# A change to a kernel

A Trainium2 kernel in raw Bass. Each change is traced through the code before it is run; then its result is given, and at the end why.

## The inputs

From the reference program:

~~~python
D_MODEL = 1024
BATCH = 1
SEQ = 256
DEPTH = 2
N_HEADS = 8
HEAD_DIM = 64
ATTN_WIDTH = N_HEADS * HEAD_DIM
ROT_DIM = HEAD_DIM // 4
ROPE_THETA = 500000.0
MOBA_BLOCK = 256
MOBA_TOPK = 3
Q_CHUNK = 32
CONV_WIDTH = D_MODEL // 2
CONV_KERNEL = 31
D_FF = 4 * D_MODEL
IN_COLS = 3 * ATTN_WIDTH + 2 * CONV_WIDTH + 2 * D_MODEL
DN_ALPHA = (2 * DEPTH) ** 0.25
DN_BETA = (8 * DEPTH) ** -0.25
ADA_SCALE = 0.1
LN_EPS = 1e-5
NEG_INF = -1e30
BLOCK = 128
A_HEADS = 8
A_PATTERNS = ((128, 1), (512, 4), (2048, 16))
A_WIDTH = A_HEADS * HEAD_DIM
B_HEADS = 4
B_QK_DIM = HEAD_DIM
B_V_DIM = 2 * HEAD_DIM
B_WIDTH = B_HEADS * B_V_DIM
C_HEADS = 8
C_Q_RANK = 768
C_KV_RANK = 256
C_NOPE = 64
C_ROPE = 32
C_V = 64
C_WIDTH = C_HEADS * C_V
ROPE_THETA_2 = 10000.0
REL_BUCKETS = 32
REL_MAX_DIST = 2048
IN_SIZES = (A_WIDTH, A_WIDTH, A_WIDTH,
            2 * B_HEADS * B_QK_DIM, 2 * B_HEADS * B_QK_DIM, B_WIDTH,
            C_Q_RANK, C_KV_RANK, C_ROPE)
N_BRANCH = 3
EPS = 1e-6
def setup_inputs(seed=0):
    out = dict(first_inputs(seed))
    for name, value in second_inputs(seed + 1).items():
        if name != "x":
            out[name + "_2"] = value
    return out
def setup_inputs(seed=0):
    import zlib
    import numpy as np
    out = dict(_drawn_inputs(seed))
    spreads = {}
    factors = {'conv_dw_b': 3.523,
     'conv_ln_g': 8.0,
     'conv_ln_b': 8.0,
     'lambda_q2_2': 3.32,
     'mla_q_norm_g_2': 8.0,
     'mla_kv_norm_g_2': 3.379}
    for name, (base, spread) in spreads.items():
        noise = np.random.default_rng([zlib.crc32(name.encode()), seed]).standard_normal(out[name].shape)
        drawn = base * np.exp(spread * noise) if base else spread * noise
        out[name] = __import__('jax').numpy.asarray(drawn.astype(out[name].dtype))
    for name, factor in factors.items():
        out[name] = (out[name] * factor).astype(out[name].dtype)
    return out
~~~

## The kernel

This version passes the check below. Parts that the changes do not touch are left out, as marked.

~~~python
from contextlib import ExitStack
import concourse.bass as bass
import numpy as np
from concourse import mybir
F32 = mybir.dt.float32
F32R = mybir.dt.float32r
I32 = mybir.dt.int32
ALU = mybir.AluOpType
ACT = mybir.ActivationFunctionType
AX = mybir.AxisListType.X
P = 128
SEQ = 256
TOKS = SEQ // P
D = 1024
DC = D // P
LAYERS = 2
NT = 512
KG = 2
RING = 4
HEADS, HD = 8, 64
AW = HEADS * HD
# ... lines 22 to 33 left out
TRI = 3 * P
# ... lines 35 to 40 left out
HT = 256
BUCKETS, AH, BH = 32, 8, 4
# ... lines 43 to 62 left out
def settle(eng, passed):
    eng.sem_inc(passed, 1)
class Weights:
    def __init__(self, nc, ctx, tag, dmas, before=None, groups=0, tiles=0):
        sb = lambda n, dt: ctx.enter_context(nc.sbuf_tensor(n, [P, RING, KG * NT], dt))
# ... lines 68 to 75 stand in the diff
        else:
            self.raw, self.hi, self.lo = before.raw, before.hi, before.lo
            self.hi_done, self.lo_done, self.used = before.hi_done, before.lo_done, before.used
            self.tile0_done = before.tile0_done
        self.raw_in = [sem(f"w_raw_in{s}_{tag}") for s in range(RING)]
        self.dmas, self.groups, self.tiles = dmas, groups, tiles
    def load(self, sp, pos, *parts):
        s = pos.slot(RING)
        assert len(parts) == self.dmas
        sp.wait_ge(self.lo_done, pos.count(1 + self.groups))
        for place, src in parts:
            sp.dma_start(place(self.raw[:, s, :]), src).then_inc(self.raw_in[s], 16)
    def split_hi(self, act, pos, cols=KG * NT):
        s = pos.slot(RING)
        act.wait_ge(self.raw_in[s], pos.over(RING).count(1, 16 * self.dmas))
        act.wait_ge(self.used, pos.count(1 + self.groups))
        act.copy(self.hi[:, s, 0:cols], self.raw[:, s, 0:cols]).then_inc(self.hi_done, 1)
    def split_lo(self, dve, pos, cols=KG * NT):
# ... lines 94 to 97 left out
    def part(self, pe, pos, lhs, k0, width, chunks, tok, out, first, last, tile_end=True):
# ... lines 99 to 102 left out
        for c in range(chunks):
# ... lines 104 to 109 left out
            mm = pe.matmul(out, a_lo, w_hi, start=False, stop=last and c == chunks - 1)
# ... lines 111 to 115 left out
    def part_in_turn(self, pe, pos, lhs, k0, width, tok, out, first, last, hi_taken, lo_taken):
# ... lines 117 to 131 left out
        for c in range(KG):
            mm = pe.matmul(out, a_lo[c], w_hi[c], start=False, stop=last and c == KG - 1)
# ... lines 134 to 137 left out
    def multiply(self, pe, pos, lhs, k0, width, chunks, outs, first, last, tile_end=True,
                 vacant=None, between=None):
        for tok, out in enumerate(outs):
            if vacant:
                vacant(tok)
            self.part(pe, pos, lhs, k0, width, chunks, tok, out, first, last, tile_end)
            if between and tok == 0:
                between()
# ... lines 146 to 149 left out
        for tok, out in enumerate(outs):
# ... lines 151 to 160 left out
    def columns(self, pe, pos, rhs, k0, outs, first, last, vacant=None):
# ... lines 162 to 188 left out
class Turns:
    def __init__(self, nc, ctx, ident, before=None, turns=0, splits=0):
        sem = lambda n: ctx.enter_context(nc.semaphore(n))
# ... lines 192 to 197 left out
        self.ident, self.turns, self.splits = ident, turns, splits
    def turn(self, pe, pos, parts):
        b = pos.slot(2)
        pe.wait_ge(self.free[b], pos.over(2).count(1 + self.turns // 2))
        for rows, cols, src in parts:
            k = src.shape[0]
            if k == P:
                t = pe.transpose(self.bank[b][0:rows, cols], src, self.ident)
            else:
                t = pe.matmul(self.bank[b][0:rows, cols], src, self.ident[0:k, 0:k], start=True, stop=True)
        t.then_inc(self.full, 1)
    def awake(self, pe, pos, n):
        b = pos.slot(2)
        pe.wait_ge(self.free[b], pos.over(2).count(1 + self.turns // 2))
        for _ in range(n):
            pe.matmul(self.bank[b][:, 0:SEQ], self.ident, self.ident.unsqueeze(1).to_broadcast([P, 2, P]), start=True, stop=True)
    def halved(self, eng, split):
        eng.wait_ge(self.hi, split.count(1 + self.splits))
    def taken(self, eng, pos):
        eng.wait_ge(self.free[pos.slot(2)], pos.over(2).count(2 + self.turns // 2))
    def take(self, act, pos, out, rows=P, cols=NT, scale=1.0, view=None):
        b = pos.slot(2)
        act.wait_ge(self.full, pos.count(1 + self.turns))
        src = self.bank[b][0:rows, 0:cols]
        return act.activation(out, view(src) if view else src, ACT.Copy, scale=scale).then_inc(self.free[b], 1)
    def take_hi(self, act, pos, out, cols=NT, scale=1.0, view=None):
# ... lines 224 to 226 left out
        act.activation(out, view(src) if view else src, ACT.Copy, scale=scale).then_inc(self.hi, 1)
    def take_lo(self, dve, pos, split, out, hi, cols=NT, scale=1.0, view=None):
# ... lines 229 to 233 left out
class Heads:
    def __init__(self, nc, ctx, sems, tag, score_banks, turn_banks, mask=None):
        sb = lambda n, s: ctx.enter_context(nc.sbuf_tensor(f"{n}_{tag}", s, F32))
        sem = lambda n: sems.enter_context(nc.semaphore(f"{n}_{tag}"))
# ... lines 238 to 247 left out
        self.S, self.T = score_banks, turn_banks
# ... lines 249 to 303 left out
    def turn(self, pe, n, h, ident):
        if h == 0:
            pe.wait_ge(self.out_done, n.count(1))
        pe.wait_ge(self.p_ready, twice(n, h).count(1))
        for b in range(3):
            t = pe.transpose(self.T[h][:, b * P:(b + 1) * P], self.p[h][:, b * P:(b + 1) * P], ident)
        t.then_inc(self.pT_full, 1)
    def take(self, act, n, h):
        act.wait_ge(self.pT_full, twice(n, h).count(1))
        act.copy(self.pT[h][:, :], self.T[h][:, 0:TRI]).then_inc(self.pT_ready, 1)
    def mix(self, pe, n, rows=None):
# ... lines 315 to 317 left out
        for h in range(2):
# ... lines 319 to 321 left out
            mm = pe.matmul(o[:, P:SEQ], v[:, 1, :], self.pT[h][:, SEQ:TRI], start=False, stop=True)
# ... lines 323 to 340 left out
T_IN, T_FF = IN1 // NT, FF1 // NT
Q0, K0, V0, A0, G0 = (n * AW for n in range(5))
GA0 = 5 * AW
# ... lines 344 to 346 left out
G1 = G_IN + 2 * G_HALF + G_SQ + T_FF * 8
N_TILES = T_IN + 2 + 2 + 2 + T_FF
IN_ORDER = [A0 // NT, G0 // NT, Q0 // NT, K0 // NT, V0 // NT] + list(range(5, T_IN))
IN_A, IN_G, IN_Q, IN_K, IN_V = range(5)
PARTS = 3 * 32 + 1
# ... lines 352 to 354 left out
F_U, F_W, F_PAIR = 0, 5, 6
# ... lines 356 to 361 left out
F_H = F_U2 + 4
F_ALL = F_H + 2
S_U, S_CONV, S_M, S_U2, S_H = 0, 4, 6, 10, 14
S_ALL = S_H + 2
# ... lines 366 to 373 stand in the diff
        sem = lambda n: sems.enter_context(nc.semaphore(n))
        ident = T.ident
        masks = sb("masks", [P, 2, P], F32R)
        H = Heads(nc, ctx, sems, "a", acc[0:2], acc[2:4], (masks[:, 0, :], masks[:, 1, :]))
        uT = (sb("uT_hi", [P, DC, SEQ], F32R), sb("uT_lo", [P, DC, SEQ], F32R))
        aT = (sb("aT_hi", [P, 4, SEQ], F32R), sb("aT_lo", [P, 4, SEQ], F32R))
        cT = tuple(part[:, 4:8, :] for part in uT)
        proj = sb("proj", [P, TOKS, IN1])
        u_rows, y_rows = proj[:, :, 0:D], proj[:, :, 0:D]
        u2_rows, tmp_rows = proj[:, :, D:2 * D], proj[:, :, 2 * D:2 * D + NT]
        conv_tok, conv_sig = proj[:, :, A0:A0 + CW], proj[:, :, G0:G0 + CW]
        r_rows, h_rows = proj[:, :, 2 * D + NT:3 * D], proj[:, :, 3 * D:3 * D + NT]
# ... lines 386 to 398 stand in the diff
        conv_wT = sb("conv_wT", [P, 4, CONV_K + 1])
        glu_rows = sb("glu_rows", [P, TOKS, P])
# ... lines 401 to 407 stand in the diff
        ang, turns_k = sb("ang", [P, 2, TOKS, RH]), sb("turns_k", [P, 2, TOKS, RH])
# ... lines 409 to 412 left out
        mod2 = ada_rest[:, 1:3, :].rearrange("p v n -> p (v n)")
# ... lines 414 to 427 stand in the diff
        glu_staged, roped = sem("glu_staged"), sem("roped")
        conv_done, conv_mv, conv_rstd = sem("conv_done"), sem("conv_mv"), sem("conv_rstd")
        conv_y, conv_tanh, conv_ready = sem("conv_y"), sem("conv_tanh"), sem("conv_ready")
        merged, h_ready, mask_ready = sem("merged"), sem("h_ready"), sem("mask_ready")
# ... lines 432 to 438 stand in the diff
            return Pos(const, (r, per))
# ... lines 440 to 443 left out
        def sync(sp):
            def ada_chunks(l, k, chunks, cols):
                return dr["w_ada"][slice(l, l + 1), :, cols].rearrange("a (p k) n -> p (a k) n", p=P)[:, k:k + chunks, :]
# ... lines 447 to 451 left out
            def ada_bias(n, l, cols, place):
                sp.wait_ge(ada_summed, n.count(2))
                sp.dma_start(place, dr["b_ada"][slice(l, l + 1), cols]).then_inc(ada_b_in, 16)
            def weights(pos, src, rows, col):
# ... lines 456 to 468 stand in the diff
                def in_tile(t, pos):
                    for g in range(4):
                        weights(pos + g, w_in, g * KG * P, bass.ds(t * NT, NT) if not isinstance(t, int)
                                else slice(t * NT, (t + 1) * NT))
                def half_bias(m):
                    ada_bias(layer(l, m, SUMS), l, slice(2 * D + m * NT, 2 * D + m * NT + NT), part_rows[P - 1:P, :])
                def half_rows(m):
# ... lines 476 to 490 stand in the diff
                    in_tile(IN_ORDER[t], layer(l, 4 * t, G1))
# ... lines 492 to 543 left out
        def gpsimd(pool):
# ... lines 545 to 550 left out
            for l in range(LAYERS):
# ... lines 552 to 554 left out
                pool.dma_start(conv_rows[0:CONV_K, :], dr["conv_dw_w"][ls].rearrange("a k c -> (a k) c")).then_inc(vec_in, 16)
                pool.dma_start(conv_rows[CONV_K:CONV_K + 1, :], dr["conv_dw_b"][ls, :]).then_inc(vec_in, 16)
                for n, name in enumerate(("conv_ln_g", "conv_ln_b")):
                    pool.dma_start(cln_vec[:, n, :], dr[name][ls, :].to_broadcast([P, CW])).then_inc(vec_in, 16)
# ... lines 559 to 562 left out
                for n, name in enumerate(("ln_mix_g", "ln_mix_b")):
                    pool.dma_start(ln_vec[:, n, :], dr[name][ls, :].to_broadcast([P, D])).then_inc(vec_in, 16)
                for m in range(2):
                    if m == 1:
                        pool.wait_ge(x_normed, layer(l, 0, 1).count(1))
                        settle(pool, passed)
                        for n, name in enumerate(("ln_ffn_g", "ln_ffn_b")):
                            pool.dma_start(ln_vec[:, n, :], dr[name][ls, :].to_broadcast([P, D])).then_inc(vec_in, 16)
                    for tok in range(TOKS):
                        norm_rstd(layer(l, 2 * m + tok, 2 * TOKS).count(1), ln_stats, ln_rstd, tok)
        def scalar(act):
# ... lines 574 to 583 stand in the diff
                act.wait_ge(ada_summed, n.count(3))
                for h, bank in enumerate(banks):
# ... lines 586 to 618 stand in the diff
                        take_u_hi(n)
# ... lines 620 to 635 stand in the diff
                for n in range(2):
                    T.take(act, layer(l, F_W + n, F_ALL), conv_wT[:, 2 * n:2 * n + 2, :], cols=2 * (CONV_K + 1),
# ... lines 638 to 705 left out
                def hidden(f, tile, last_group, fill, before, after, sums=None):
# ... lines 707 to 726 left out
                    else:
                        W.wait_used(act, before + 3)
                        for b in range(2):
                            act.wait_ge(prod_free[b], tile.count(2))
# ... lines 731 to 738 left out
                ada_take(layer(l, SUMS - 1 if l < LAYERS - 1 else HALVES, SUMS), ada_rest[:, 3, :], prod)
        def vector(dve):
# ... lines 741 to 754 stand in the diff
                dve.drain()
                dve.bn_aggr(mv[:, tok, :], stats[:, tok, 0:parts, :].rearrange("p a s -> p (a s)")).then_inc(done, 1)
            def normed(out, rows, tok, g, b):
                dve.scalar_tensor_tensor(out, rows, mv[:, tok, 0:1], g, ALU.subtract, ALU.mult)
# ... lines 759 to 764 stand in the diff
            dve.memset(part_rows[:, :], 0.0)
            dve.drain().then_inc(part_zero, 1)
# ... lines 767 to 769 left out
            dve.scalar_tensor_tensor(c_act[:, :], c_act[:, :], 1.0, c_col[:, :], ALU.add, ALU.mult)
            dve.drain()
# ... lines 772 to 781 stand in the diff
            for f in range(2):
# ... lines 783 to 795 left out
            dve.drain()
# ... lines 797 to 809 stand in the diff
                              view=lambda s: s.rearrange("p (c t) -> p c t", c=4))
                def next_u(tok, h):
                    cols = slice(h * NT, (h + 1) * NT)
# ... lines 813 to 849 stand in the diff
                    last_residual(1, 0)
# ... lines 851 to 864 left out
                def gated(c):
                    if c == 0:
                        for tok in range(TOKS):
                            dve.wait_ge(prod_free[tok], layer(l, IN_G, N_TILES).count(2))
# ... lines 869 to 897 left out
                def steps(n):
                    nonlocal step_n
                    while n > 0:
                        c, k = divmod(step_n, CONV_K)
# ... lines 902 to 910 stand in the diff
                gated(0)
# ... lines 912 to 919 left out
                for tok in range(TOKS):
                    dve.wait_ge(prod_free[tok], layer(l, IN_K, N_TILES).count(2))
# ... lines 922 to 1148 left out
        def tensor(pe):
            def vacated(tile_n):
                return lambda tok: pe.wait_ge(prod_free[tok], tile_n.count(1))
            def tile(pos, tile_n, lhs, k0, groups, outs):
                for g in range(groups):
                    W.multiply(pe, pos + g, lhs, k0 + KG * g, NT, KG, outs, g == 0, g == groups - 1,
                               vacant=vacated(tile_n) if g == 0 else None)
            def sum_rows(banks, rows, last=False):
                for h, bank in enumerate(banks):
                    mm = pe.matmul(bank[:, :], ones[:, :], rows[:, h * NT:(h + 1) * NT], start=True, stop=last)
                if last:
                    mm.then_inc(ada_summed, 1)
            def rows_turn(pos, rows, chunk0):
                T.turn(pe, pos, [(P, slice(c * P, (c + 1) * P), rows[:, (chunk0 + c) * P:(chunk0 + c + 1) * P])
                                 for c in range(4)])
# ... lines 1164 to 1197 stand in the diff
                                                            for tok in range(TOKS)])
                def gated_turn(c):
                    pe.wait_ge(glu_staged, layer(l, c, PAIRS).count(1))
                    T.turn(pe, layer(l, F_GLU[c], F_ALL), [(P, slice(tok * P, (tok + 1) * P), glu_rows[:, tok, :]) for tok in range(TOKS)])
                def mod_rows(m):
                    for i in range(4):
# ... lines 1204 to 1215 stand in the diff
                def conv_w_turns():
                    pe.wait_ge(vec_in, layer(l, 4, 8).count(0, 16))
                    for n in range(2):
                        T.turn(pe, layer(l, F_W + n, F_ALL),
                               [(P, slice(c * (CONV_K + 1), (c + 1) * (CONV_K + 1)),
# ... lines 1221 to 1230 stand in the diff
                mod_sum(0, acc[2])
# ... lines 1232 to 1279 left out
                early, late = [b[:, :] for b in acc[0:2]], [b[:, :] for b in acc[2:4]]
# ... lines 1281 to 1414 left out
class BiasRows:
    def __init__(self, nc, ctx, dr, scratch):
        sem = lambda n: ctx.enter_context(nc.semaphore(n))
        self.dr, self.scratch = dr, scratch
        self.tables_in, self.summed, self.copied, self.in_dram = (
            sem(n) for n in ("bias_tables_in", "bias_summed", "bias_copied", "bias_in_dram"))
    def lay(self, cols):
        self.buckets = cols[0:BUCKETS + 2, 0:REL]
        self.rows = cols[0:AH + BH, REL:2 * REL]
        self.table = cols[0:BUCKETS + 2, 2 * REL:2 * REL + AH + BH]
    def load(self, sp):
        for place, src in ((self.buckets, self.dr["bias_rows"]), (self.table[0:BUCKETS, :], self.dr["rel_bias_table_2"]),
                           (self.table[BUCKETS:BUCKETS + 2, :], self.dr["bias_kinds"])):
            sp.dma_start(place, src).then_inc(self.tables_in, 16)
    def multiply(self, pe, bank):
        pe.wait_ge(self.tables_in, 48)
        pe.matmul(bank[0:AH + BH, 0:REL], self.table, self.buckets, start=True, stop=True).then_inc(self.summed, 1)
    def copy(self, act, bank):
        act.wait_ge(self.summed, 1)
        act.copy(self.rows, bank[0:AH + BH, 0:REL]).then_inc(self.copied, 1)
# ... lines 1435 to 1437 left out
def second_block(nc, sems, dr, out, scratch, bias_rows, x_res, W, T, prod, acc, prod_free, mix_g, mix_in, x_sq, x_squares, x_rstd,
                 hide, small):
    ctx = ExitStack()
    with ctx:
        sb = lambda n, s, dt=F32: ctx.enter_context(nc.sbuf_tensor(n, s, dt))
        sem = lambda n: sems.enter_context(nc.semaphore(n))
        ident = T.ident
        H = Heads(nc, ctx, sems, "b", acc[0:2], acc[2:4])
        uT = (sb("hT_hi", [P, DC, SEQ], F32R), sb("hT_lo", [P, DC, SEQ], F32R))
# ... lines 1447 to 1449 left out
        proj = sb("proj_b", [P, TOKS, IN2])
# ... lines 1451 to 1456 left out
        bias = sb("bias", [P, AH + BH, TRI])
# ... lines 1458 to 1474 left out
        consts_in, bias_in, bias_turned, bias_out = (sem(n) for n in ("consts_in_b", "bias_in", "bias_turned", "bias_out"))
# ... lines 1476 to 1485 left out
        scaled, out_done = sem("x_scaled"), sem("out_done")
# ... lines 1487 to 1491 left out
        def layer(r, const, per):
            return Pos(const, (r, per))
# ... lines 1494 to 1513 left out
                def in_tile(t, pos):
                    for g in range(4):
                        rows(pos + g, ws["w_in"], g * KG * P, bass.ds(t * IN2_W, IN2_W), IN2_W)
# ... lines 1517 to 1618 left out
            def split(pos, n, cols=KG * NT):
                for g in range(n):
                    W.split_hi(act, pos + g, cols)
            def take_tile(tile, last_group, outs, cols, banks):
                for tok, out in enumerate(outs):
                    W.wait_tile(act, tok, tile, last_group)
                    act.copy(out, banks[tok][:, 0:cols]).then_inc(prod_free[tok], 1)
# ... lines 1626 to 1828 left out
            def split(pos, n, cols=KG * NT):
                for g in range(n):
                    W.split_lo(dve, pos + g, cols)
# ... lines 1832 to 2133 left out
            def vacated(tile_n):
                return lambda tok: taken_tiles(pe, tok, tile_n, 1)
            def tile(pos, tile_n, lhs, k0, groups, width=NT):
                for g in range(groups):
                    W.multiply(pe, pos + g, lhs, k0 + KG * g, width, KG, outs(width), g == 0, g == groups - 1,
                               vacant=vacated(tile_n) if g == 0 else None)
# ... lines 2140 to 2361 left out
def program(nc, dr, out, scratch):
    with ExitStack() as ctx:
        sb = lambda n, s, dt=F32: ctx.enter_context(nc.sbuf_tensor(n, s, dt))
# ... lines 2365 to 2371 stand in the diff
        prod, acc = [bank(f"prod{t}") for t in range(TOKS)], [bank(f"acc{n}") for n in range(4)]
        prod_free = [ctx.enter_context(nc.semaphore(f"prod_free{t}")) for t in range(TOKS)]
        first_W = Weights(nc, ctx, "a", 1)
        second_W = Weights(nc, ctx, "b", 2, first_W, GROUPS1, TILES1)
# ... lines 2376 to 2385 stand in the diff
                dve.memset(ones[:, :], 1.0)
                for n, value in enumerate((LN_EPS, RMS_EPS, -0.5, 0.5)):
# ... lines 2388 to 2394 stand in the diff
            @block.sync
# ... lines 2396 to 2421 left out
    rows = np.zeros((BUCKETS + 2, REL), np.float32)
    rows[bucket[past], np.arange(REL)[past]] = -1.0
    rows[BUCKETS] = np.where(patterns > 0, -np.log(np.maximum(patterns, 1)), BIG)
# ... lines 2425 to 2441 left out
def kernel(**inputs):
# ... lines 2443 to 2445 left out
    arrays, dr = {}, {}
    for name, value in {**inputs, **shape_constants()}.items():
        a = np.ascontiguousarray(value)
        arrays[f"in_{name}_dram"] = a
        dr[name] = nc.dram_tensor(f"in_{name}_dram", a.shape, mybir.dt.from_np(a.dtype), kind="ExternalInput").ap()
# ... lines 2451 to 2455 left out
~~~

## The check

Each version is built for the chip and then run in the instruction-level simulator with its race detector on. The run must end, and the outputs must be finite and agree with the reference within bounds. A version can fail by a data race, a semaphore race, a deadlock, NaN or inf, wrong values, a read of memory that it has not written, or a refusal by the build. The simulator fills memory that was never written with NaN and refuses most reads of bytes that still belong to an earlier tile.

## Change 1, to the kernel above

~~~diff
--- before.py
+++ after.py
@@ -68,8 +68,6 @@
         sem = lambda n: ctx.enter_context(nc.semaphore(n))
         if before is None:
             self.raw = sb("w_raw", F32)
-            with ExitStack() as spare:
-                self.spare = spare.enter_context(nc.sbuf_tensor("w_spare", [P, 2 * RING, KG * NT], F32))
             self.hi, self.lo = sb("w_hi", F32R), sb("w_lo", F32R)
             self.hi_done, self.lo_done, self.used = sem("w_hi_done"), sem("w_lo_done"), sem("w_used")
             self.tile0_done = sem("tile0_done")
@@ -366,8 +364,8 @@
 TWO_PI_PARTS = (6.28125, 0.0019340515136718750, 1.2556659146e-06)
 MAGIC = 12582912.0
 PI_BELOW = 3.1415925
-def first_block(nc, sems, dr, x_res, W, T, prod, acc, prod_free, mix_g, mix_in, hide, ones, small, load_constants, consts_in,
-                bias_rows):
+def first_block(nc, sems, dr, x_res, W, T, prod, acc, prod_free, mix_g, mix_in, hide, ones, small, load_ident, load_x, load_hide,
+                ident_in, x_in, hide_in, bias_rows):
     ctx = ExitStack()
     with ctx:
         sb = lambda n, s, dt=F32: ctx.enter_context(nc.sbuf_tensor(n, s, dt))
@@ -386,13 +384,15 @@
         ada_raw = sb("ada_raw", [P, 4, D])
         ada_acc = proj[:, 0, 0:D]
         gate2_raw = [proj[:, slot, GC0:GC0 + D] for slot in range(2)]
-        first_b = proj[0:1, 1, 2 * D:4 * D]
+        xT = proj[:, 1, GA0:GA0 + DC * SEQ].rearrange("p (c t) -> p c t", c=DC)
+        u_part = proj[:, 0, 0:KG * SEQ].rearrange("p (c t) -> p c t", c=KG)
+        b_rows = proj[0:2 * DC, 1, 0:P]
         bias_rows.lay(proj[:, 0, D:2 * D])
         ada_b = sb("ada_b", [P, D])
         ada_first = sb("ada_first", [P, 2, D])
         ada_rest = sb("ada_rest", [P, 4, D])
-        first_acc = ada_first[:, 0, :]
-        first_raw = [W.spare[:, s, :] for s in range(2 * RING)] + [part[:, s, :] for part in (ada_raw, ada_rest) for s in range(4)]
+        head_raw = (ada_raw, ada_rest)
+        b_cols, head_mod = sb("b_cols", [P, 2, DC]), sb("head_mod", [P, 4, 2, KG])
         ln_vec = sb("ln_vec", [P, 2, D])
         cln_vec = ln_vec[:, 0, :].rearrange("p (n c) -> p n c", n=2)
         conv_rows = proj[0:CONV_K + 1, 0, GC0:GC0 + CW]
@@ -401,7 +401,7 @@
         hpad = sb("hpad", [P, 2, CONV_K - 1 + SEQ])
         conv_acc = [[sb(f"conv_acc{n}_{part}", [P, SEQ]) for part in range(2)] for n in range(2)]
         part_rows, pick = sb("part_rows", [P, NT]), sb("pick", [P, P])
-        c_wide = sb("c_wide", [P, DC, P])
+        c_wide = sb("c_wide", [P, DC, 32])
         c_col, c_act = sb("c_col", [P, DC]), sb("c_act", [P, DC])
         pos_i, pos_f = sb("pos_i", [P, TOKS], I32), sb("pos_f", [P, TOKS])
         freq = sb("freq", [P, RH])
@@ -414,14 +414,16 @@
         eps, half_neg = small[:, 0, 0:1], small[:, 2, 0:1]
         ada_in = [sem(f"ada_in{s}") for s in range(4)]
         ada_used = [sem(f"ada_used{s}") for s in range(2)]
-        first_b_in, ada_b_in = sem("first_b_in"), sem("ada_b_in")
+        ada_b_in = sem("ada_b_in")
         ada_b_zero, first_zero, next_b_in, next_done = (sem(n) for n in ("ada_b_zero", "first_zero", "next_b_in", "next_done"))
         gate2_in, gate2_used = [sem(f"gate2_in{slot}") for slot in range(2)], sem("gate2_used")
         passed = sem("passed")
         ada_summed, ada_taken = sem("ada_summed"), sem("ada_taken")
         part_taken, pick_in, part_zero = sem("part_taken"), sem("pick_in"), sem("part_zero")
-        first_ada_in = [sem(f"first_ada_in{i}") for i in range(2 * DC)]
-        first_acc_done, first_used = sem("first_acc_done"), sem("first_used")
+        head_in = [[sem(f"head_in{b}{i}") for i in range(4)] for b in range(2)]
+        head_summed, head_taken, head_cols_done = sem("head_summed"), sem("head_taken"), sem("head_cols_done")
+        b_in, b_turned, b_taken = sem("b_in"), sem("b_turned"), sem("b_taken")
+        head_mod_done, head_hi, head_u = sem("head_mod_done"), sem("head_hi"), sem("head_u")
         first_in, freq_in, c_tanh, c_ready = sem("first_in"), sem("freq_in"), sem("c_tanh"), sem("c_ready")
         ang_ready, trig_ready = sem("ang_ready"), sem("trig_ready")
         vec_in, u_ready, u2_ready = sem("vec_in"), sem("u_ready"), sem("u2_ready")
@@ -432,7 +434,6 @@
         down0_done = sem("down0_done")
         squared, hidden_hi, hidden_lo = sem("squared"), sem("hidden_hi"), sem("hidden_lo")
         ln_stats, ln_rstd, x_normed, x_ready = sem("ln_stats"), sem("ln_rstd"), sem("x_normed"), sem("x_ready")
-        FIRST = [(v, k) for k in range(6) for v in (1, 0)] + [(1, 6), (1, 7), (0, 6), (0, 7)]
         HALVES = 2 + PAIRS
         SUMS, FILLS, BIASES = HALVES + 3, 4 * HALVES + 2 * DC, HALVES + 1
         def layer(r, const, per):
@@ -456,13 +457,15 @@
                 W.load(sp, pos, (lambda place: place.rearrange("p (c n) -> p c n", c=KG),
                                  src[:, rows if not isinstance(rows, int) else slice(rows, rows + KG * P), col]
                                  .rearrange("a (c p) n -> p (a c) n", p=P)))
-            for i, (v, k) in enumerate(FIRST):
-                if i == 8:
-                    bias_rows.load(sp)
-                if i == 12:
-                    load_constants(sp)
-                sp.dma_start(first_raw[i], ada_chunks(0, k, 1, slice(v * D, (v + 1) * D)).rearrange("p a n -> p (a n)"))\
-                  .then_inc(first_ada_in[i], 16)
+            def head_chunks(g):
+                if g >= 2:
+                    sp.wait_ge(head_summed, g - 1)
+                for h in range(2):
+                    place = head_raw[g % 2][:, 2 * h:2 * h + 2, :].rearrange("p s (k v n) -> p (s k) v n", k=2, v=2)
+                    for v in range(2):
+                        at = v * D + g * KG * P
+                        sp.dma_start(place[:, :, v, :], ada_chunks(0, 4 * h, 4, slice(at, at + KG * P))).then_inc(head_in[g % 2][2 * h + v], 16)
+            load_ident(sp)
             for l in range(LAYERS):
                 ls = slice(l, l + 1)
                 w_in, w_up, w_down = dr["w_in"][ls], dr["w_up"][ls], dr["w_down"][ls]
@@ -476,15 +479,22 @@
                     for i in range(4):
                         ada_fill(layer(l, 4 * m + i, FILLS), layer(l, 2 * m + i // 2, FILLS // 2), l, 2 * i, 2,
                                  slice(2 * D + m * NT, 2 * D + m * NT + NT), NT)
-                in_tile(IN_ORDER[0], layer(l, 0, G1))
                 if l == 0:
+                    for g in range(4):
+                        head_chunks(g)
+                        if g == 0:
+                            load_x(sp)
+                            sp.dma_start(pick[:, :], dr["pick"]).then_inc(pick_in, 16)
+                            bias_rows.load(sp)
+                        for t in range(2):
+                            weights(layer(l, 2 * g + t, G1), w_in, g * KG * P, slice(IN_ORDER[t] * NT, (IN_ORDER[t] + 1) * NT))
+                    load_hide(sp)
                     sp.wait_ge(ada_b_zero, 1)
                     sp.wait_ge(part_zero, 1)
-                    sp.dma_start(pick[:, :], dr["pick"]).then_inc(pick_in, 16)
-                in_tile(IN_ORDER[1], layer(l, 4, G1))
-                if l == 0:
-                    sp.wait_ge(first_used, 10)
-                    sp.wait_ge(first_acc_done, 2)
+                    sp.wait_ge(head_cols_done, 4)
+                else:
+                    in_tile(IN_ORDER[0], layer(l, 0, G1))
+                    in_tile(IN_ORDER[1], layer(l, 4, G1))
                 half_bias(0)
                 half_rows(0)
                 for t in range(2, 4):
@@ -574,10 +584,10 @@
             def split(pos, n=4):
                 for g in range(n):
                     W.split_hi(act, pos + g)
-            def take_tile(tile, last_group, outs, func=ACT.Copy, scale=1.0, done=None):
+            def take_tile(tile, last_group, outs, func=ACT.Copy, scale=1.0, banks=prod):
                 for tok, out in enumerate(outs):
                     W.wait_tile(act, tok, tile, last_group)
-                    act.activation(out, prod[tok][:, :], func, scale=scale).then_inc(prod_free[tok], 1)
+                    act.activation(out, banks[tok][:, :], func, scale=scale).then_inc(prod_free[tok], 1)
             def hpad_take(c, l):
                 T.take(act, layer(l, F_GLU[c], F_ALL), hpad[:, c % 2, CONV_K - 1:], cols=SEQ, scale=0.5)
             def ada_take(n, out, banks):
@@ -586,33 +596,42 @@
                     a = act.copy(out[:, h * NT:(h + 1) * NT], bank[:, :])
                 a.then_inc(ada_taken, 1)
             act.dma_start(c_col[:, :], dr["c"].rearrange("a (p k) -> p (a k)", p=P)).then_inc(first_in, 16)
-            act.dma_start(first_b, dr["b_ada"][0:1, 0:2 * D]).then_inc(first_b_in, 16)
+            act.dma_start(b_rows, dr["b_ada"][0:1, 0:2 * D].rearrange("a (r n) -> (a r) n", n=P)).then_inc(b_in, 16)
             act.dma_start(pos_i[:, :], dr["positions"].rearrange("a (t p) -> p (a t)", p=P),
                           allow_slow_non_contiguous=True).then_inc(freq_in, 16)
             act.dma_start(freq[:, :], dr["inv_freq"].to_broadcast([P, RH])).then_inc(freq_in, 16)
             act.wait_ge(first_in, 16)
             act.activation(c_act[:, :], c_col[:, :], ACT.Tanh, scale=0.5).then_inc(c_tanh, 1)
+            for n in range(4):
+                T.take(act, Pos(F_U + n), xT[:, 2 * n:2 * n + 2, :].rearrange("p c t -> p (c t)"))
+            def head_split(g):
+                act.wait_ge(head_summed, g + 1)
+                act.copy(part_rows[0:PARTS, :], acc[2][0:PARTS, :]).then_inc(head_taken, 1)
+                if g == 0:
+                    bias_rows.copy(act, acc[0])
+                W.split_hi(act, Pos(2 * g))
+                act.wait_ge(head_mod_done, g + 1)
+                for c in range(KG):
+                    act.activation(uT[0][:, KG * g + c, :], xT[:, KG * g + c, :], ACT.Identity, bias=head_mod[:, g, 0, c:c + 1],
+                                   scale=head_mod[:, g, 1, c:c + 1]).then_inc(head_hi, 1)
+                W.split_hi(act, Pos(2 * g + 1))
+            head_split(0)
+            head_split(1)
             act.wait_ge(ang_ready, 1)
             act.activation(trig[:, :, :, :], ang[:, :, :, :], ACT.Sin).then_inc(trig_ready, 1)
-            bias_rows.copy(act, prod[0])
-            act.wait_ge(first_used, 4)
+            head_split(2)
+            head_split(3)
             for l in range(LAYERS):
                 def take_u_hi(n):
                     T.take_hi(act, layer(l, F_U + n, F_ALL),
                               uT[0][:, 4 * (n % 2):4 * (n % 2) + 4, n // 2 * P:(n // 2 + 1) * P],
                               view=lambda s: s.rearrange("p (c t) -> p c t", c=4))
                 if l == 0:
-                    split(layer(l, 0, G1), 1)
-                    act.wait_ge(bias_rows.in_dram, 16)
-                    take_u_hi(0)
-                    split(layer(l, 1, G1), 1)
-                    take_u_hi(1)
-                    split(layer(l, 2, G1), 2)
-                    take_u_hi(2)
-                    act.wait_ge(consts_in, 48)
+                    act.wait_ge(ident_in, 16)
+                    act.wait_ge(hide_in, 16)
                     act.copy(masks[:, 0, :], ident)
                     act.copy(masks[:, 1, :], hide[:, 0:P]).then_inc(mask_ready, 1)
-                    take_u_hi(3)
+                    act.wait_ge(bias_rows.in_dram, 16)
                 else:
                     split(layer(l, 0, G1))
                     for n in range(4):
@@ -620,16 +639,23 @@
                 def part_take(m):
                     act.wait_ge(ada_used[1], layer(l, 2 * m + 1, FILLS // 2).count(3))
                     act.copy(part_rows[0:PARTS, :], acc[0][0:PARTS, :]).then_inc(part_taken, 1)
-                def in_take(t):
-                    take_tile(layer(l, t, N_TILES), layer(l, 3 + 4 * t, G1),
+                def in_take(t, last_group=None, banks=prod):
+                    take_tile(layer(l, t, N_TILES), layer(l, 3 + 4 * t, G1) if last_group is None else last_group,
                               [proj[:, tok, IN_ORDER[t] * NT:(IN_ORDER[t] + 1) * NT] for tok in range(TOKS)],
-                              *((ACT.Tanh, 0.5) if t == IN_G else ()))
-                split(layer(l, 4, G1), 3)
-                in_take(0)
-                split(layer(l, 7, G1), 1)
-                split(layer(l, 8, G1), 3)
-                in_take(1)
-                split(layer(l, 11, G1), 1)
+                              *((ACT.Tanh, 0.5) if t == IN_G else ()), banks=banks)
+                if l == 0:
+                    split(layer(l, 8, G1), 2)
+                    in_take(0, layer(l, 6, G1))
+                    split(layer(l, 10, G1), 1)
+                    in_take(1, layer(l, 7, G1), acc[0:2])
+                    split(layer(l, 11, G1), 1)
+                else:
+                    split(layer(l, 4, G1), 3)
+                    in_take(0)
+                    split(layer(l, 7, G1), 1)
+                    split(layer(l, 8, G1), 3)
+                    in_take(1)
+                    split(layer(l, 11, G1), 1)
                 part_take(0)
                 hpad_take(0, l)
                 split(layer(l, 12, G1), 1)
@@ -741,14 +767,6 @@
             def split(pos, n=4):
                 for g in range(n):
                     W.split_lo(dve, pos + g)
-            def first_chunk(i, k, cols=slice(0, D)):
-                dve.wait_ge(first_ada_in[i], 16)
-                if k == 0:
-                    dve.tensor_scalar(first_acc[:, cols], first_raw[i][:, cols], c_act[:, 0:1], None, ALU.mult)
-                else:
-                    dve.scalar_tensor_tensor(first_acc[:, cols], first_raw[i][:, cols], c_act[:, k:k + 1], first_acc[:, cols],
-                                             ALU.mult, ALU.add)
-                return dve.drain()
             def part_stats(rows, tok, h):
                 dve.bn_stats(stats[:, tok, h, :], rows[:, h * NT:(h + 1) * NT])
             def mean_var(tok, parts, done):
@@ -759,6 +777,7 @@
                 dve.drain()
                 return dve.scalar_tensor_tensor(out, out, rstd[:, tok:tok + 1], b, ALU.mult, ALU.add)
             for s, n in ((W.lo_done, RING), (ada_used[0], 2), (ada_used[1], 2), (ada_summed, 2), (ada_taken, 2), (x_ready, 1), (gate2_used, 2),
+                         (W.used, RING), (T.hi, 4), (u_ready, 4),
                          (prod_free[0], 1), (prod_free[1], 1), (T.free[0], 1), (T.free[1], 1), (H.out_done, 1)):
                 dve.sem_inc(s, n)
             dve.memset(hpad[:, :, 0:CONV_K - 1], 0.0)
@@ -772,10 +791,31 @@
             dve.tensor_scalar(c_act[:, :], c_act[:, :], 0.5, None, ALU.mult)
             dve.drain()
             for k in range(DC):
-                dve.tensor_scalar(c_wide[:, k, :], ones[:, :], c_act[:, k:k + 1], None, ALU.mult)
+                dve.tensor_scalar(c_wide[:, k, :], ones[:, 0:32], c_act[:, k:k + 1], None, ALU.mult)
             dve.drain().then_inc(c_ready, 1)
-            late = [(i, k) for i, (v, k) in enumerate(FIRST) if v == 0]
-            first_chunk(*late[0])
+            def head_part(g):
+                dve.wait_ge(head_cols_done, g + 1)
+                at = 8 * g
+                dve.tensor_tensor(head_mod[:, g, :, :], acc[3][:, at:at + 8].rearrange("p (v c n) -> p v c n", v=2, c=KG)[:, :, :, 0],
+                                  b_cols[:, :, KG * g:KG * g + KG], ALU.add)
+                dve.drain().then_inc(head_mod_done, 1)
+                if g == 0:
+                    for n in range(2):
+                        T.taken(dve, Pos(F_U + 2 + n))
+                for c in range(KG):
+                    dve.tensor_scalar(u_part[:, c, :], xT[:, KG * g + c, :], head_mod[:, g, 1, c:c + 1], head_mod[:, g, 0, c:c + 1],
+                                      ALU.mult, ALU.add)
+                dve.drain()
+                dve.wait_ge(head_hi, KG * (g + 1))
+                dve.tensor_tensor(uT[1][:, KG * g:KG * g + KG, :], u_part, uT[0][:, KG * g:KG * g + KG, :].bitcast(F32), ALU.subtract)\
+                   .then_inc(head_u, 1)
+                split(Pos(2 * g), 2)
+            dve.wait_ge(b_turned, 1)
+            turned = acc[3][:, 64:64 + 2 * DC].rearrange("p (v c) -> p v c", v=2)
+            dve.tensor_copy(b_cols[:, 0, :], turned[:, 0, :])
+            dve.tensor_scalar(b_cols[:, 1, :], turned[:, 1, :], 1.0, None, ALU.add)
+            dve.drain().then_inc(b_taken, 1)
+            head_part(0)
             dve.wait_ge(freq_in, 32)
             dve.tensor_copy(pos_f[:, :], pos_i[:, :])
             dve.drain()
@@ -797,13 +837,12 @@
             dve.tensor_scalar(ang[:, 0], ang[:, 0], 0.5 * np.pi, None, ALU.add)
             dve.drain()
             dve.tensor_scalar(flat(ang), flat(ang), PI_BELOW, -PI_BELOW, ALU.min, ALU.max).then_inc(ang_ready, 1)
-            for i, k in late[1:DC - 1]:
-                first_chunk(i, k)
-                if k == RING - 1:
-                    dve.sem_inc(W.used, RING)
+            for g in range(1, 4):
+                head_part(g)
+            for tok in range(TOKS):
+                dve.wait_ge(x_in[tok], 16)
             for l in range(LAYERS):
                 first = lambda v: ada_first[:, v, :]
-                dve.wait_ge(consts_in, 48)
                 def take_u_lo(n):
                     place = lambda p: p[:, 4 * (n % 2):4 * (n % 2) + 4, n // 2 * P:(n // 2 + 1) * P]
                     T.take_lo(dve, layer(l, F_U + n, F_ALL), layer(l, S_U + n, S_ALL), place(uT[1]), place(uT[0]),
@@ -813,37 +852,7 @@
                     if h == 0:
                         dve.wait_ge(ln_rstd, layer(l - 1, TOKS + tok, 2 * TOKS).count(1))
                     normed(u_rows[:, tok, cols], x_res[:, tok, cols], tok, first(1)[:, cols], first(0)[:, cols]).then_inc(u_ready, 1)
-                if l == 0:
-                    halves = [slice(h * NT, (h + 1) * NT) for h in range(2)]
-                    def scaled(tok, h):
-                        dve.scalar_tensor_tensor(u_rows[:, tok, halves[h]], acc[2 + h][:, :], 1.0, x_res[:, tok, halves[h]],
-                                                 ALU.add, ALU.mult)
-                    def shifted(tok, h):
-                        dve.drain()
-                        rows = u_rows[:, tok, halves[h]]
-                        dve.tensor_tensor(rows, rows, acc[h][:, :], ALU.add).then_inc(u_ready, 1)
-                    first_chunk(*late[DC - 1], halves[0]).then_inc(first_acc_done, 1)
-                    dve.wait_ge(first_used, 8)
-                    scaled(0, 0)
-                    first_chunk(*late[DC - 1], halves[1]).then_inc(first_acc_done, 1)
-                    dve.wait_ge(first_used, 9)
-                    shifted(0, 0)
-                    split(layer(l, 0, G1), 1)
-                    take_u_lo(0)
-                    scaled(0, 1)
-                    dve.wait_ge(first_used, 10)
-                    shifted(0, 1)
-                    split(layer(l, 1, G1), 1)
-                    take_u_lo(1)
-                    split(layer(l, 2, G1), 1)
-                    scaled(1, 0)
-                    shifted(1, 0)
-                    split(layer(l, 3, G1), 1)
-                    take_u_lo(2)
-                    scaled(1, 1)
-                    shifted(1, 1)
-                    take_u_lo(3)
-                else:
+                if l > 0:
                     last_residual(0, 0)
                     last_residual(0, 1)
                     split(layer(l, 0, G1), 1)
@@ -902,9 +911,9 @@
                         m = min(n, CONV_K - k)
                         taps(c, k, k + m)
                         step_n, n = step_n + m, n - m
-                for i in range(4):
+                for i in range(4 if l > 0 else 0):
                     split(layer(l, 4 + i, G1), 1)
-                    if l > 0 and i < TOKS:
+                    if i < TOKS:
                         dve.drain()
                         normed(x_res[:, i, :], x_res[:, i, :], i, ln_vec[:, 0, :], ln_vec[:, 1, :]).then_inc(x_ready, 1)
                 split(layer(l, 8, G1), 3)
@@ -1164,34 +1173,56 @@
             outs = [prod[tok][:, :] for tok in range(TOKS)]
             for _ in range(6):
                 pe.matmul(prod[1][:, 0:P], ones[:, :], ones[:, :], start=True, stop=True)
+            def head_rows(g):
+                for h in range(2):
+                    for v in range(2):
+                        pe.wait_ge(head_in[g % 2][2 * h + v], 16 * (g // 2 + 1))
+                    for k in range(4 * h, 4 * h + 4):
+                        c = k % 4 * 32
+                        mm = pe.matmul(acc[2][c:c + 32, :], c_wide[:, k, :], head_raw[g % 2][:, k // 2, k % 2 * NT:(k % 2 + 1) * NT],
+                                       start=k < 4, stop=k >= 4)
+                mm.then_inc(head_summed, 1)
+            def head_cols(g):
+                pe.wait_ge(head_taken, g + 1)
+                for n in range(2 * KG):
+                    mm = pe.matmul(acc[3][:, 8 * g + 2 * n:8 * g + 2 * n + 2], part_rows[:, n * P:(n + 1) * P], pick[:, 0:2],
+                                   start=True, stop=True)
+                mm.then_inc(head_cols_done, 1)
+            def head_group(g, t, between=None):
+                W.multiply(pe, Pos(2 * g + t), uT, KG * g, NT, KG, [bank[:, :] for bank in (prod, acc[0:2])[t]], g == 0, g == 3,
+                           vacant=vacated(Pos(0)) if g == 0 and t == 0 else None, between=between)
+            pe.wait_ge(ident_in, 16)
+            pe.wait_ge(b_in, 16)
+            pe.matmul(acc[3][:, 64:64 + 2 * DC], b_rows, ident[0:2 * DC, 0:2 * DC], start=True, stop=True).then_inc(b_turned, 1)
             pe.wait_ge(c_ready, 1)
-            for i, (v, k) in enumerate(FIRST):
-                if v == 0:
-                    continue
-                if k == 5:
-                    bias_rows.multiply(pe, prod[0])
-                pe.wait_ge(first_ada_in[i], 16)
-                for h in range(2):
-                    mm = pe.matmul(acc[2 + h][:, :], c_wide[:, k, :], first_raw[i][:, h * NT:(h + 1) * NT],
-                                   start=k == 0, stop=k == DC - 1)
-                mm.then_inc(first_used, 1)
-                if k < 4:
-                    if k == 0:
-                        pe.wait_ge(first_b_in, 16)
-                    bank, at = ((2, D), (3, D + NT), (0, 0), (1, NT))[k]
-                    pe.matmul(acc[bank][:, :], ones[0:1, :], first_b[:, at:at + NT], start=bank < 2, stop=False)
-            for h in range(2):
-                pe.wait_ge(first_acc_done, h + 1)
-                pe.matmul(acc[h][:, :], ones[:, :], first_acc[:, h * NT:(h + 1) * NT], start=False, stop=True).then_inc(first_used, 1)
+            head_rows(0)
+            for tok in range(TOKS):
+                pe.wait_ge(x_in[tok], 16)
+            for n in range(4):
+                T.turn(pe, Pos(F_U + n), [(P, slice((c * TOKS + tok) * P, (c * TOKS + tok + 1) * P),
+                                           x_res[:, tok, (2 * n + c) * P:(2 * n + c + 1) * P]) for c in range(2) for tok in range(TOKS)])
+            pe.wait_ge(pick_in, 16)
+            pe.wait_ge(part_zero, 1)
+            pe.wait_ge(b_taken, 1)
+            head_cols(0)
+            bias_rows.multiply(pe, acc[0])
+            for g in range(4):
+                pe.wait_ge(head_u, g + 1)
+                head_group(g, 0)
+                if g < 3:
+                    head_rows(g + 1)
+                if g == 0:
+                    pe.wait_ge(bias_rows.copied, 1)
+                head_group(g, 1, (lambda: head_cols(g + 1)) if g < 3 else None)
             for l in range(LAYERS):
-                pe.wait_ge(consts_in, 48)
                 def u_turn(n):
                     pe.wait_ge(u_ready, layer(l, n, 4).count(1))
                     rows_turn(layer(l, F_U + n, F_ALL), u_rows[:, n // 2, :], 4 * (n % 2))
-                W.turned_tile(pe, layer(l, 0, G1), uT, NT, outs, u_turn,
-                              lambda n: T.taken(pe, layer(l, F_U + n, F_ALL)), vacated(layer(l, 0, N_TILES)),
-                              lambda n, k: T.awake(pe, layer(l, F_U + n, F_ALL), k), 0 if l == 0 else 4, 3,
-                              lambda n: T.halved(pe, layer(l, S_U + n, S_ALL)))
+                if l > 0:
+                    W.turned_tile(pe, layer(l, 0, G1), uT, NT, outs, u_turn,
+                                  lambda n: T.taken(pe, layer(l, F_U + n, F_ALL)), vacated(layer(l, 0, N_TILES)),
+                                  lambda n, k: T.awake(pe, layer(l, F_U + n, F_ALL), k), 4, 3,
+                                  lambda n: T.halved(pe, layer(l, S_U + n, S_ALL)))
                 def conv_turn(c):
                     pe.wait_ge(conv_done, layer(l, c, PAIRS).count(1))
                     T.turn(pe, layer(l, F_TAPS[c], F_ALL), [(P, slice(tok * P, (tok + 1) * P), conv_acc[c % 2][0][:, tok * P:(tok + 1) * P])
@@ -1204,12 +1235,10 @@
                         pe.wait_ge(ada_in[i], layer(l, 4 * m + i, FILLS).over(4).count(1, 16))
                         for k in range(2 * i, 2 * i + 2):
                             c = k % 4 * 32
-                            mm = pe.matmul(acc[0][c:c + 32, :], c_wide[:, k, 0:32], ada_raw[:, i, k % 2 * NT:(k % 2 + 1) * NT],
+                            mm = pe.matmul(acc[0][c:c + 32, :], c_wide[:, k, :], ada_raw[:, i, k % 2 * NT:(k % 2 + 1) * NT],
                                            start=k < 4, stop=k >= 4)
                         mm.then_inc(ada_used[i % 2], 1)
                 def mod_sum(m, bank):
-                    if l == 0 and m == 0:
-                        pe.wait_ge(pick_in, 16)
                     pe.wait_ge(part_taken, layer(l, m, HALVES).count(1))
                     pe.wait_ge(ada_b_in, layer(l, m, BIASES).count(1, 16))
                     pe.matmul(bank[:, :], pick[:, :], part_rows[:, :], start=True, stop=True).then_inc(ada_summed, 1)
@@ -1221,10 +1250,15 @@
                                  conv_rows[:, (2 * n + c) * P:(2 * n + c + 1) * P]) for c in range(2)])
                 def in_group(t, g):
                     W.multiply(pe, layer(l, 4 * t + g, G1), uT, KG * g, NT, KG, outs, g == 0, g == 3,
-                               vacant=vacated(layer(l, t, N_TILES)) if g == 0 else None)
-                tile(layer(l, 4, G1), layer(l, 1, N_TILES), uT, 0, 4, outs)
-                mod_rows(0)
-                in_group(2, 0)
+                               vacant=vacated(layer(l, t - 1 if l == 0 and t == 2 else t, N_TILES)) if g == 0 else None)
+                if l == 0:
+                    in_group(2, 0)
+                    vacated(layer(l, 2, N_TILES))(0)
+                    mod_rows(0)
+                else:
+                    tile(layer(l, 4, G1), layer(l, 1, N_TILES), uT, 0, 4, outs)
+                    mod_rows(0)
+                    in_group(2, 0)
                 gated_turn(0)
                 conv_w_turns()
                 in_group(2, 1)
@@ -2365,7 +2399,8 @@
         x_res = sb("x_res", [P, TOKS, D])
         ident, hide = sb("ident", [P, P]), sb("hide", [P, TRI])
         ones, small = sb("ones", [P, P]), sb("small", [P, 4, 4])
-        consts_in = ctx.enter_context(nc.semaphore("consts_in"))
+        ident_in, hide_in = (ctx.enter_context(nc.semaphore(n)) for n in ("ident_in", "hide_in"))
+        x_in = [ctx.enter_context(nc.semaphore(f"x_in{tok}")) for tok in range(TOKS)]
         mix_g, mix_in = sb("mix_g", [P, D]), ctx.enter_context(nc.semaphore("mix_g_in"))
         x_sq, x_squares, x_rstd = sb("x_sq", [P, 2, TOKS]), sb("x_squares", [P, TOKS]), sb("x_rstd", [P, 3, TOKS])
         bank = lambda n: ctx.enter_context(nc.psum_tensor(n, [P, NT], F32))
@@ -2376,10 +2411,13 @@
         first_T = Turns(nc, ctx, ident[:, :])
         second_T = Turns(nc, ctx, ident[:, :], first_T, TURNS1, SPLITS1)
         bias_rows = BiasRows(nc, ctx, dr, scratch)
-        def load_constants(sp):
-            sp.dma_start(x_res[:, :, :], dr["x"].rearrange("a (t p) d -> p (a t) d", p=P)).then_inc(consts_in, 16)
-            sp.dma_start(ident[:, :], dr["identity"]).then_inc(consts_in, 16)
-            sp.dma_start(hide[:, :], dr["causal"]).then_inc(consts_in, 16)
+        def load_ident(sp):
+            sp.dma_start(ident[:, :], dr["identity"]).then_inc(ident_in, 16)
+        def load_x(sp):
+            for tok in range(TOKS):
+                sp.dma_start(x_res[:, tok, :], dr["x"][0, tok * P:(tok + 1) * P, :]).then_inc(x_in[tok], 16)
+        def load_hide(sp):
+            sp.dma_start(hide[:, :], dr["causal"]).then_inc(hide_in, 16)
         with nc.Block() as block:
             @block.vector
             def _(dve):
@@ -2388,7 +2426,7 @@
                     dve.memset(small[:, n, :], value)
                 dve.drain()
         first = first_block(nc, ctx, dr, x_res, first_W, first_T, prod, acc, prod_free, mix_g, mix_in, hide[:, :], ones, small,
-                            load_constants, consts_in, bias_rows)
+                            load_ident, load_x, load_hide, ident_in, x_in, hide_in, bias_rows)
         second = second_block(nc, ctx, dr, out, scratch, bias_rows, x_res, second_W, second_T, prod, acc, prod_free, mix_g, mix_in,
                               x_sq, x_squares, x_rstd, hide[:, :], small)
         with nc.Block() as block:
~~~

### Trace

1. Hunks in order.
- Weights: `w_spare` goes.
- Signature: separate ident, x and hide loads and semaphores.
- Buffers: `xT`, `u_part`, `b_rows` as views of `proj`; `head_raw` = `ada_raw`, `ada_rest`; `b_cols`, `head_mod` added; `c_wide` is 32 wide.
- Semaphores: 20 out (16 `first_ada_in`, `first_b_in`, `first_acc_done`, `first_used`, `consts_in`), 21 in.
- sync: `head_chunks`, weights of tiles 0 and 1 interleaved, wait on `head_cols_done` 4.
- scalar: takes into `xT`, `head_split`, `in_take` with explicit banks.
- vector: pre-increments on `W.used`, `T.hi`, `u_ready`; `head_part`.
- tensor: `head_rows`, `head_cols`, `head_group`, tile 1 in acc[0:2], vacancy of tile 2 changed.
- program: the loaders.

2. Do the `proj` views fit and stay apart? IN1 = 4608 and GA0 = 2560, so `xT` is token 1, 2560:4608, exactly to the end. `u_part` is token 0, 0:512. `b_rows` is token 1, 0:128. The bias rows lie in token 0, 1024:2048. `conv_rows` is token 0 from GC0, so pool's early DMA misses `xT`. `in_take(0)` writes 1536:2048 over the bias rows, behind `act.wait_ge(bias_rows.in_dram, 16)`. `in_take(1)` writes 2048:2560. Tiles 5 and up reach `xT` only after group 7. The views are disjoint while live.

3. Is the modulation in the right order? `"p s (k v n) -> p (s k) v n"` with n = 256 gives chunk k 512 columns: v=0 then v=1. `head_rows` reads `k // 2, k % 2 * NT`, the same place. Column block n=0,1 is shift, n=2,3 is scale, features 256g+128c+m. `head_cols` writes 8g+2n, read back as (v c n)[...,0]. `b_rows` row 8v+c is turned into column 8v+c, and 1.0 is added to v=1. So u = x(1+scale)+shift, as in the removed `scaled`/`shifted`. Row 127 of `part_rows` is still zero, since the bias DMA waits for `head_cols_done` 4.

4. Are the x turns laid out right? Turn n puts (c, tok) at column (2c+tok)*128, taken into `xT[:, 2n:2n+2, :]` flattened, so t = 128tok + row. That agrees with the token slices of uT.

5. Could acc[2] be overwritten while ACT reads it? `head_rows(g+1)` follows `head_cols(g)` on PE, which waits `head_taken` g+1. The start flags fall on k<4, one per 32-partition quadrant; k=4..7 accumulate, and the PSUM page makes zero regions per bank and quadrant, so the four groups do not clear each other. `part_rows` is rewritten after `head_summed` g+2, a later PE matmul than `head_cols(g)`; the TensorE page has matmuls complete in program order. Ordered.

6. Does acc[3] collide? PE turns the bias, DVE reads it, PE waits `b_taken` before `head_cols(0)`. `head_cols(g+1)` lies in `head_group(g,1)`, after `head_u` g+1, which DVE raises after its read of acc[3]. Each 2-column matmul is complete in itself, so cleared bits harm none.

7. Does ACT read its own `xT` writes unordered? g=0 and g=1 read takes 0 and 1. PE waits for their `T.free` at turns 2 and 3, then `head_cols(0)` leads to `head_mod_done`. Takes 2 and 3 are waited for by DVE: `T.taken(dve, Pos(F_U + 2 + n))` is count 3 on each bank, 1 pre-increment plus two takes. `head_mod_done` 2 and later come after that. All four are covered for ACT, and for DVE directly.

8. Ring positions. SP loads position 2g+t with rows of g and columns of `IN_ORDER[t]`; PE multiplies the same. ACT splits 2g, 2g+1 and DVE both. `split_hi(4)` needs `used` 5 = 4 + group 0; `split_hi(6)` needs group 2, whose multiply needs `head_u` 2, raised in `head_part(1)`, with no need of position 6. `split_hi(7)` needs group 3, whose `head_cols(2)` needs `head_taken` 3, made at the start of `head_split(2)`. No cycle.

9. Can the ang work block? ACT waits `head_mod_done` 2 in `head_split(1)` while DVE does ang first; ang needs only `freq_in`. Then ACT finds `ang_ready` set. SP: chunks(2) waits `head_summed` 1, weights(4) waits lo of group 0; both need only earlier loads. Bias tables are loaded after the first chunks, before anything that needs them. The second fill of each `head_in` semaphore follows its first wait through `head_summed`.

10. Tile 1 in acc[0:2]. acc[0] held the bias product; PE waits `bias_rows.copied` before `head_group(0,1)`. Tile 0 ends in group 6 and tile 1 in group 7, matching the explicit last groups. Tile 2 reuses prod after `prod_free` 2, in_take(0): `t - 1` gives that. `mod_rows(0)` writes acc[0] after `vacated(layer(l, 2, N_TILES))(0)`, `prod_free[0]` 3, in_take(1). For acc[1], tile 3 demands 4 on both tokens; its next writer is in left-out lines.

11. Layer 0 after the head: ACT splits 8, 9, takes tile 0, splits 10 (group 6), takes tile 1, splits 11 (group 7). DVE skips 4..7, already split, and does 8..10. PE group 8 needs only split 8 and in_take(0). This advances.

12. Pre-increments for skipped work: `T.hi` 4 stands for S_U, next is S_CONV = 4, wanting 5. `u_ready` 4 makes layer 1's first wait 5. `T.full` and `T.free` advance by real turns. Counts agree.

13. `ada_raw` refill: SP waits `head_cols_done` 4, after `head_rows(3)`. `ada_rest` is read last there too. Slot refills for g=2,3 wait `head_summed` 1 and 2.

14. Operands: `head_part` has one PSUM input; bias and scale pointers are [P,1]; K=16 matmul starts at partition 0. `c_wide` readers printed use 32 columns. Any left-out use of `consts_in`, and the semaphore total, which rises by one, cannot be seen.

15. Weighing: no printed line fails. The riskiest new access is ACT's read of `xT` takes 2 and 3, closed by `T.taken` ahead of the later `head_mod_done`; next is acc[0], closed by `prod_free[0]` 3. The remaining doubt is the unseen acc[1] writer and `wait_tile`. The forecast is a pass.

Verdict before the run: it passes the check (chance of passing: 80 in 100).

### Result

The version passed the check.

## Why change 1 passed

A near version failed with a data race:

~~~text
PsumBankConflict: PSUM bank conflict (core 0): PE WRITE(acc3) and the earlier DVE READ(acc3) both use PSUM bank 5, partitions 0-31, and nothing orders them: the earlier instruction is DVE instruction #20 and engine PE is only synchronized with DVE instructions through #18.
Prior Instruction I-4921 : DVE TensorScalarPtr out=[dt.float32@b_cols_set+8:[[16, 128], [1, 8]]] in=[dt.float32@acc3_set+72:[[512, 128], [1, 8]], 1] op0=AluOpType.add reverse0=False op1=AluOpType.bypass reverse1=False apply_transpose=False is_tensor_scalar_addr=False is_scalar_tensor_tensor=False is_tensor_tensor_scan=False negate_second_output=False 
[cut]
~~~

From that version to this one:

~~~diff
--- before.py
+++ after.py
@@ -423,5 +423,5 @@
         head_in = [[sem(f"head_in{b}{i}") for i in range(4)] for b in range(2)]
         head_summed, head_taken, head_cols_done = sem("head_summed"), sem("head_taken"), sem("head_cols_done")
-        b_in, b_turned = sem("b_in"), sem("b_turned")
+        b_in, b_turned, b_taken = sem("b_in"), sem("b_turned"), sem("b_taken")
         head_mod_done, head_hi, head_u = sem("head_mod_done"), sem("head_hi"), sem("head_u")
         first_in, freq_in, c_tanh, c_ready = sem("first_in"), sem("freq_in"), sem("c_tanh"), sem("c_ready")
@@ -815,5 +815,5 @@
             dve.tensor_copy(b_cols[:, 0, :], turned[:, 0, :])
             dve.tensor_scalar(b_cols[:, 1, :], turned[:, 1, :], 1.0, None, ALU.add)
-            dve.drain()
+            dve.drain().then_inc(b_taken, 1)
             head_part(0)
             dve.wait_ge(freq_in, 32)
@@ -1204,5 +1204,5 @@
             pe.wait_ge(pick_in, 16)
             pe.wait_ge(part_zero, 1)
-            pe.wait_ge(b_turned, 1)
+            pe.wait_ge(b_taken, 1)
             head_cols(0)
             bias_rows.multiply(pe, acc[0])
~~~

The tightest place is acc[3]. PE turns the first-layer bias into columns 64 to 79 of it, and DVE reads them with `tensor_copy` and `tensor_scalar`. PE then writes columns 0 to 7 of the same bank in `head_cols(0)`. The columns are disjoint, but the PSUM page sets the rule by bank and 32-partition quadrant, whatever the address. DVE's reads must therefore end before PE writes there. `dve.drain().then_inc(b_taken, 1)` and `pe.wait_ge(b_taken, 1)` secure that.

The near version had a bare `dve.drain()`, and PE waited on `b_turned`, which PE's own transposing matmul raises, so that wait said nothing about DVE. The message names the pair's earlier side. It reads `acc3_set+72` and writes `b_cols_set+8`, eight columns each, which is the scale half (64 + 8) of the `tensor_scalar` with add. It is DVE #20, while PE was ordered only through #18, likely by `c_ready`. The PE write is likely `head_cols(0)`, since its instruction is cut off.

The later rounds are held otherwise. `head_cols(g+1)` runs inside `head_group(g, 1)`, after `head_u` g+1, which DVE raises after its acc[3] read in `head_part(g)`. The PSUM page reports a collision error and wrong read data for such overlaps on trn2. The near version on a chip was not run.

The trace in hindsight. The forecast was right. Step 6 decided it: "PE waits `b_taken` before `head_cols(0)`" is the exact edge that the near version lacked. Step 15 nevertheless ranked `xT` and acc[0] as riskiest and did not name acc[3]. The recounts hold: 20 semaphores out and 21 in, `T.taken` at 3, `used` 5 for `split_hi(4)`, `prod_free` 2 and 3, next `T.hi` 5. Steps 10, 14 and 15 left open the next writer of acc[1], `wait_tile`, unseen uses of `consts_in` and the semaphore total. The pass settles these for the build and the simulator, not for a chip.

To carry over. When a change lets TensorE write a PSUM bank and 32-partition quadrant that VectorE has just read, even at other columns, find a wait on TensorE for a semaphore that is raised only once VectorE's last read has completed, as by a `drain` behind it; a semaphore that TensorE itself raises does not order it.
